# A change to a kernel

A Trainium2 kernel in raw Bass. Each change is traced through the code before it is run; then its result is given, and at the end why.

## The inputs

From the reference program:

~~~python
D_MODEL = 1024
BATCH = 1
SEQ = 256
DEPTH = 2
SSD_HEADS = 16
SSD_HEAD_DIM = 64
D_SSD = SSD_HEADS * SSD_HEAD_DIM
SSD_GROUPS = 2
SSD_STATE = 128
SSD_CONV = 4
SSD_CHUNK = 256
CONV_DIM = D_SSD + 2 * SSD_GROUPS * SSD_STATE
ATT_HEADS = 8
ATT_HEAD_DIM = 128
D_ATT = ATT_HEADS * ATT_HEAD_DIM
IDX_HEADS = 8
IDX_HEAD_DIM = 64
TOPK_MAX = 256
Q_BLOCK = 128
ROPE_THETA = 500000.0
ATT_ROPE_DIM = ATT_HEAD_DIM // 4
IDX_ROPE_DIM = IDX_HEAD_DIM // 4
D_MIX = D_SSD + D_ATT
D_FF = 2816
EPS = 1e-6
MIX_SPLITS = (D_SSD, CONV_DIM, SSD_HEADS, D_ATT, D_ATT, D_ATT,
              IDX_HEADS * IDX_HEAD_DIM, IDX_HEAD_DIM, IDX_HEADS)
SPLIT_POINTS = tuple(int(p) for p in np.cumsum(MIX_SPLITS)[:-1])
D_IN_PROJ = sum(MIX_SPLITS)
GRID_W = 64
CTX_LEN = 256
HEAD_DIM = 64
CONV_W = 512
CONV_K = 31
NA_HEADS = 8
NA_W = NA_HEADS * HEAD_DIM
NA_KH_MAX = 8
NA_KW = 16
NA_QCW = 16
NA_KCW = 32
NA_NCB = GRID_W // NA_QCW
GQA_Q_HEADS = 8
GQA_KV_HEADS = 2
N_BRANCH = 3
NEG = -1e30
def setup_inputs(seed=0):
    out = dict(first_inputs(seed))
    for name, value in second_inputs(seed + 1).items():
        if name != "x":
            out[name + "_2"] = value
    return out
def setup_inputs(seed=0):
    import zlib
    import numpy as np
    out = dict(_drawn_inputs(seed))
    spreads = {}
    factors = {'ssd_norm': 2.9,
     'norm_ffn2': 4.273,
     'final_norm': 2.768,
     'b_mod_2': 4.257,
     'norm1_g_2': 6.229,
     'norm2_g_2': 2.67,
     'conv_b_2': 8.0,
     'conv_ln_g_2': 6.093,
     'conv_ln_b_2': 8.0,
     'na_rpb_2': 8.0,
     'q_norm_g_2': 8.0,
     'k_norm_g_2': 8.0}
    for name, (base, spread) in spreads.items():
        noise = np.random.default_rng([zlib.crc32(name.encode()), seed]).standard_normal(out[name].shape)
        drawn = base * np.exp(spread * noise) if base else spread * noise
        out[name] = jnp.asarray(drawn.astype(out[name].dtype))
    for name, factor in factors.items():
        out[name] = (out[name] * factor).astype(out[name].dtype)
    return out
~~~

## The kernel

This version passes the check below. Parts that the changes do not touch are left out, as marked.

~~~python
from contextlib import ExitStack
import concourse.bass as bass
from concourse import mybir
F32 = mybir.dt.float32
F32R = mybir.dt.float32r
I32 = mybir.dt.int32
ALU = mybir.AluOpType
ACT = mybir.ActivationFunctionType
AX = mybir.AxisListType
P = 128
D = 1024
T = 256
KD = D // P
DEPTH = 2
FF = 2816
# ... lines 16 to 19 left out
SSD_H, SSD_P = 16, 64
# ... lines 21 to 35 left out
GRID = 64
RPB_R, RPB_C = 15, 31
PADC = 128
C2_A, C2_NAQ, C2_NAK, C2_NAV, C2_GQ, C2_GKV, C2_GATE = 0, 1024, 1536, 2048, 2560, 3072, 3328
NW = 6
SLOT = 2048
PC = 256
FF_IN_PIECES = 2 * FF // PC
FF_OUT_PIECES = 12
FF_PIECES = FF_IN_PIECES + FF_OUT_PIECES
NUP = 3
MIX_ORDER = [("xbc", 6), ("dk", 1), ("qidx", 2), ("dkT", 1), ("z", 4), ("qkv", 12)]
MIX_IN_ITEMS = sum(n for _, n in MIX_ORDER)
MIX_IN_PIECES = MIX_IN_ITEMS - 1
DK, DK_KW = 128, 56
MIX_OUT_PIECES = 8
BEFORE_QKV, BEFORE_QKV_PIECES = MIX_IN_ITEMS - 12, MIX_IN_PIECES - 12
MOD_PIECES = 24
MOD_TURNS = MOD_PIECES // 4
MOD_W = 32
THIRDS = 8
FILLED_START = 4
TWO_PI = 6.283185307179586
TP1 = 6.28125
TP2 = 0.0019350051879882812
# ... lines 61 to 68 stand in the diff
    for slot in slots:
# ... lines 70 to 80 stand in the diff
FILLS = mix_fills()
assert len(QKV_AT) == 12 and len(MOD_AT) == MOD_PIECES
def layer_pieces():
    out, item, thirds = [], 0, 0
    def ff(name):
# ... lines 86 to 90 left out
        for i in range(FF_OUT_PIECES):
            out.append((name + "_out", i, item + i // 3 if i % 3 == 2 else ("third", thirds + i // 3 * 2 + i % 3)))
        item += FF_OUT_PIECES // 3
        thirds += THIRDS
    ff("ffn1")
# ... lines 96 to 109 stand in the diff
    return out, item
LAYER1, ITEMS1 = layer_pieces()
PIECES1 = len(LAYER1)
assert ITEMS1 % 2 == 0
MIX_ITEM = FF_IN_PIECES + FF_OUT_PIECES // 3
MIX_PIECE = FF_IN_PIECES + FF_OUT_PIECES
# ... lines 116 to 134 stand in the diff
MIXO_AT_UNITS = (4, 5, 6, 7)
KEYS = (128, 256)
UNIT_KEYS = (slice(0, 128), slice(128, 384))
# ... lines 138 to 141 left out
PAIRS = SSD_H // 2
# ... lines 143 to 152 left out
assert all(sum(n for steps in layer for n in steps if isinstance(n, int)) == KC2 * TAPS2 for layer in LEAD)
# ... lines 154 to 160 left out
    at = -1
    if last:
        at = put(at, "mean", 0, 0, 1)
    at = put(at, "gate", 0, 0, 2)
    at = put(at, "var" if last else "mean", 0, 0, 1)
    at = put(at, "gate", 0, 1, 2)
    if not last:
        at = put(at, "var", 0, 0, 1)
    for n in (2, 3):
        at = put(at, "gate", 0, n, 2)
    for n in range(4):
        at = put(at, "branch", 0, n, 1 if last else 2)
    for n in range(4):
        at = put(at, "gate", 1, n, 4 if not last and n == 3 else 2)
    for n in range(4):
        at = put(at, "branch", 1, n, 1 if last else 2)
    for n in range(4):
        at = put(at, "gate", 2, n, 2 if last and n < 3 else 4)
# ... lines 179 to 181 left out
def woven_items():
    items = []
    for steps in WEAVES:
        at, order = {}, []
        for slot in sorted(steps):
# ... lines 187 to 190 left out
        for i, key in enumerate(order):
# ... lines 192 to 204 left out
    at = 0
# ... lines 206 to 226 left out
class Piece:
    def __init__(self, name, i, layer, end, slot, use, before):
        self.name, self.i, self.layer, self.end = name, i, layer, end
        self.slot, self.use, self.before = slot, use, before
# ... lines 231 to 276 stand in the diff
            mixed += 1
        item = item_end
    return out
PIECES = plan_pieces()
PARAMS = {}
def param_rows():
    at = 0
# ... lines 284 to 292 left out
def program(nc, g, out):
    with ExitStack() as ctx:
        address = {}
        def sb(name, cols, dt=F32):
# ... lines 297 to 300 left out
        ring = sb("ring", NW * SLOT)
# ... lines 302 to 304 left out
        sq_flat = sb("sq", 2 * KD * T)
        sq = sq_flat[:, :].rearrange("p (h c t) -> p h c t", h=2, c=KD)
        R = sb("R", 12288)
        Q = sb("Q", 6144)
        G = sb("G", 3584)
        A2 = sb("A2", 2048)
# ... lines 311 to 324 left out
        def squares_of(nh):
            if nh == 2:
                return sq
            return G[:, 0:KD * T].rearrange("p (h c t) -> p h c t", h=1, c=KD)
        sq_sum = G[:, KD * T:KD * T + 2 * T]
        slots = [ring[:, i * SLOT:(i + 1) * SLOT] for i in range(NW)]
# ... lines 331 to 337 stand in the diff
        h_whole = hT_flat[:, :].rearrange("p (c e t) -> p c e t", c=KD, e=2)[:, :, 1, :]
        hid_pair = over("hid_pair", "R", 0, 2 * KF * T).rearrange("p (c e t) -> p c e t", c=KF, e=2)
        hid_up, hid_low = hid_pair[:, :, 0, :], hid_pair[:, :, 1, :]
        hid_whole = R[:, 0:2 * KF * T].rearrange("p (c e t) -> p c e t", c=KF, e=2)[:, :, 1, :]
# ... lines 342 to 348 left out
        IW = 648
        idxt = R[:, 9264:9264 + 2 * IW].rearrange("p (s n) -> p s n", s=2)
        qiT = R[:, 10560:10560 + 1024].rearrange("p (c t) -> p c t", c=4)
        kiT = R[:, 11584:11584 + T]
        qkv = Q[:, :].rearrange("p (s n) -> p s n", s=2)
# ... lines 354 to 391 left out
        def h2_low(k, first, nh, t0=0, t=T):
# ... lines 393 to 426 left out
        take.at = 0
# ... lines 428 to 439 left out
        r_col = pos_col
# ... lines 441 to 445 left out
        freq_row = angle[:, 7, 0, :]
        root = pT[1]
# ... lines 448 to 454 stand in the diff
            if layer is None:
                return params[:, at:at + 1]
            at += layer * per
            return params[:, at:at + 1]
        landed = [sem(f"weights_landed{i}") for i in range(NW)]
        gemm_filled = sem("gemm_filled")
        pair_free = [sem("pair_free0"), sem("pair_free1")]
# ... lines 462 to 484 left out
        up1_ready, low1_ready, h1_up_ready = (sem(n) for n in ("up1_ready", "low1_ready", "h1_up_ready"))
# ... lines 486 to 529 left out
        class Chain:
# ... lines 531 to 536 left out
            def settle(self):
                if self.n:
                    self.eng.wait_ge(self.sem, (self.base + self.n))
# ... lines 540 to 551 left out
        mod = modraw[:, :].rearrange("p (l c v) -> p l c v", l=DEPTH, v=2)
# ... lines 553 to 566 left out
        def chunk_done(layer, pair_):
            kind, c, qt = pair_
            whole = qt == 1 if layer == DEPTH - 1 else kind.endswith("c")
# ... lines 570 to 575 left out
        def filled(eng, item):
            eng.wait_ge(gemm_filled, (item + (FILLED_START + 1)))
        def evicted(eng, item):
            eng.wait_ge(pair_free[item % 2], (item // 2 + 2))
# ... lines 580 to 584 left out
        def has_landed(eng, pos):
            eng.wait_ge(landed[PIECES[pos].slot], 16 * PIECES[pos].use)
        def ended(eng, end):
            if isinstance(end, tuple):
                eng.wait_ge(third_used, end[1] + (FILLED_START + 1))
            else:
                filled(eng, end)
        def split1_low(eng, pos):
# ... lines 593 to 600 stand in the diff
            eng.tensor_tensor(lowers[piece.slot], slots[piece.slot], uppers2[piece.up].bitcast(F32), ALU.subtract)\
               .then_inc(low2_ready, 1)
        class SplitFFN:
# ... lines 604 to 607 left out
            def width(self, p):
                i = p - FF_IN_PIECES
                return (KF - 2 * KD) * PC if i >= 0 and i % 3 == 2 else SLOT
            def split(self, p):
# ... lines 612 to 618 left out
            def used(self, eng, p):
# ... lines 620 to 624 left out
                else:
                    eng.wait_ge(third_used, (self.n * THIRDS + (FILLED_START + 2 * (i // 3) + i % 3 + 1)))
# ... lines 627 to 640 left out
        for layer in range(DEPTH):
# ... lines 642 to 651 left out
        def _(sp):
# ... lines 653 to 729 left out
        def _(pool):
# ... lines 731 to 811 left out
            for layer in range(DEPTH):
                last = layer == DEPTH - 1
                nT = T if last else 2 * T
                _, item_end = layer2_pieces(item, layer)
                all_evicted(pool, (item))
                pool.memset(cin, 0.0).then_inc(cin_pad, 1)
                def load_bias(n):
# ... lines 819 to 821 left out
                    for rr in range(2):
                        first = (layer * 8 + h) * RPB_R + RPB_R // 2 - (2 * qt + rr)
                        src = bass.AP(rpb_scratch.tensor, first * PADC, [[1, GRID], [PADC, 4], [1, GRID]])
                        dst = bias_na[rr * GRID:(rr + 1) * GRID, n % 2, :].rearrange("p (a b) -> p a b", a=4)
# ... lines 826 to 878 left out
        def _(act):
            act.dma_start(ident[:, :], g["c_ident"]).then_inc(ident_landed, 16)
            for name, first, count, src in param_dmas()[0]:
                act.dma_start(prow[first:first + count, 0, :], src).then_inc(gains_landed, 16)
            for name, first, count, src in param_dmas()[1][0::2]:
                act.dma_start(prow[first % P:first % P + count, first // P, :], src).then_inc(params_landed, 16)
# ... lines 885 to 900 left out
            def item_done(first):
                return lambda i: evicted(act, first + i)
            def split1_up(pos):
                piece = PIECES[pos]
                has_landed(act, pos)
# ... lines 906 to 912 stand in the diff
                if piece.up_before is not None:
                    ended(act, piece.up_before)
                act.activation(uppers2[piece.up], slots[piece.slot], ACT.Copy).then_inc(up2_ready, 1)
# ... lines 916 to 949 left out
            def norm_root(n, to):
                act.wait_ge(ssq_filled, n + 1)
                act.activation(to, M[0][:, 0:T], ACT.Sqrt, bias=eps_col, scale=1.0 / D).then_inc(root_ready, 1)
            def ffn_h(f, chunks):
                for c in chunks:
                    act.wait_ge(h_whole_ready, (f.n - 2 * DEPTH) * KD + c + 1)
                    act.activation(h_up[:, c, :], h_whole[:, c, :], ACT.Copy).then_inc(h_up_ready, 1)
            def half_up(layer, half, whole, n, chunks):
                for c in chunks:
                    act.wait_ge(h_scaled, n * KD + c + 1)
                    act.activation(h2_up[:, half, c, :], whole[:, c, :], ACT.Identity,
                                   bias=mod[:, layer, c, half:half + 1]).then_inc(h2_up_ready, 1)
            def split_up(f, p):
                slot, _ = piece_of(f.pos + p)
# ... lines 964 to 986 left out
            def ffn(f, ahead=None):
# ... lines 988 to 1007 left out
                for p in range(FF_IN_PIECES, FF_PIECES):
# ... lines 1009 to 1034 left out
                    n, third = divmod(p - FF_IN_PIECES, 3)
# ... lines 1036 to 1047 left out
            def glu_gate(it, n, nT):
                filled(act, it)
                act.activation(glu[n % 2][:, 0:nT], pair[it % 2][1][:, 0:nT], ACT.Sigmoid).then_inc(glu_ready, 1)
            def take_item(it, dsts, func=ACT.Copy):
                for n, (dst, src) in enumerate(dsts):
                    ins = act.activation(dst, src, func)
                    if n == len(dsts) - 1:
                        ins.then_inc(pair_free[it % 2], 1)
            def take_tokens(it, dsts):
                for n, (dst, src) in enumerate(dsts):
# ... lines 1058 to 1063 stand in the diff
                return bank[:, :].rearrange("p (s n) -> p s n", s=2)
            def exp_unit(u0, i):
# ... lines 1066 to 1082 left out
            def turn_pair(u0, j):
                for e in range(2):
                    act.wait_ge(pT_filled, u0 + 2 * j + e + 1)
                    act.activation(pT2[e], M[2 + e][:, :], ACT.Copy).then_inc(pT_ready, 1)
            def out_pair(o0, j, dst, n):
                act.wait_ge(o_filled, o0 + j + 1)
                act.activation(dst, M[2][:, 0:n], ACT.Copy).then_inc(o_ready, 1)
            def turn_unit(u0, i):
# ... lines 1091 to 1093 left out
                act.activation(pT[i % 2][:, 0:UNIT_W], M[2][:, 0:UNIT_W], ACT.Copy).then_inc(pT_ready, 1)
            def out_unit(u0, i, dst):
                act.wait_ge(o_filled, (u0 + (i + 1)))
                act.activation(dst, M[3][:, 0:T], ACT.Copy).then_inc(ya_up_ready, 1)
            for l in range(DEPTH):
                items, poss = l * ITEMS1, l * PIECES1
# ... lines 1100 to 1109 left out
                mix = items + MIX_ITEM
                mixp = poss + MIX_PIECE
                split1_up(mixp + 2)
                for i in range(6):
# ... lines 1114 to 1119 left out
                    if i == 1:
                        act.wait_ge(r_col_filled, l + 1)
                        act.activation(r_col, M[1][:, 0:2], ACT.Copy).then_inc(r_col_ready, 1)
                    evicted(act, it)
                    for c in (2 * i, 2 * i + 1):
                        act.activation(xconv[:, c, :], xraw[:, c, 0:T], ACT.Identity, bias=pcol("conv_b", c, l, KC1),
                                       scale=pcol("conv_w", c, l, TAPS1 * KC1)).then_inc(first_tap, 1)
                it = mix + 6
                filled(act, it)
                act.activation(dkT, banks(it)[0][:, 0:T], ACT.Copy).then_inc(dkT_ready, 1)
                act.wait_ge(dkT_ready, l + 1)
                act.sem_inc(pair_free[it % 2], 1)
                split1_up(mixp + 9)
                act.wait_ge(r_col_ready, l + 1)
# ... lines 1134 to 1140 stand in the diff
                dk = banks(it)[0][:, 0:2 * DK].rearrange("p (s n) -> p s n", s=2)
                take_tokens(it, [(idxt[:, :, 512:576], dk[:, :, DK_KW:DK_KW + 64]),
                               (idxt[:, :, 640:648], dk[:, :, DK_KW + 64:DK]), (dtr, dk[:, :, 0:SSD_H])])
# ... lines 1144 to 1148 left out
                for i in range(4):
# ... lines 1150 to 1159 left out
                    for c in range(3 * i, 3 * i + 3):
                        act.wait_ge(conv_ready, (l * KC1 + (c + 1)))
# ... lines 1162 to 1177 stand in the diff
                for u in range(8):
                    take_fills("logit", u - 1)
# ... lines 1180 to 1201 left out
                def y_up(gr):
                    act.wait_ge(ys_whole_ready, 2 * l + gr + 1)
                    c = slice(4 * gr, 4 * gr + 4)
                    act.activation(ys_pair[:, c, 0, :], ysT[:, c, :], ACT.Copy).then_inc(ys_up_ready, 1)
                def qk_turned(j):
                    act.wait_ge(qkT_filled, l * 8 + j + 1)
                    dst = (qT if j < 4 else kT)[:, 2 * (j % 4):2 * (j % 4) + 2, :]
                    act.activation(dst, qk_bank(j)[:, :].rearrange("p (h t) -> p h t", h=2), ACT.Copy)\
                       .then_inc(qkT_ready, 1)
                for i in range(PAIRS):
                    act.wait_ge(seg_ready, l * PAIRS + i + 1)
# ... lines 1213 to 1215 left out
                    if i == PAIRS - 1:
                        root_table()
                        y_root(0)
# ... lines 1219 to 1225 stand in the diff
                y_squares(1)
                for j in range(2, 5):
# ... lines 1228 to 1232 left out
                for i in range(ATT_H + 3):
                    if i == 2:
                        turn_unit(u0, 0)
                    if i < ATT_H:
                        exp_unit(u0, i)
                        take_fills("unit", i)
# ... lines 1239 to 1250 stand in the diff
                        split_up(f, 0)
                        split_up(f, 1)
# ... lines 1253 to 1256 left out
            item, pos, unit, outs_ = ITEM2, PIECE2, UNITS1, UNITS1
# ... lines 1258 to 1262 left out
            def shift(layer):
                for c in range(KD):
                    if c == 4:
                        act.wait_ge(x_ssq_filled, 1)
                        act.activation(x_root, M[0][:, 0:T], ACT.Sqrt, bias=eps_col, scale=1.0 / D).then_inc(x_root_ready, 1)
# ... lines 1268 to 1270 left out
                    act.activation(h2_up[:, 0, c, :], h2_whole[0][:, c, :], ACT.Identity,
                                   bias=mod[:, layer, c, 0:1]).then_inc(h2_up_ready, 1)
            for layer in range(DEPTH):
                last = layer == DEPTH - 1
                nh, nT = (1, T) if last else (2, 2 * T)
                _, item_end = layer2_pieces(item, layer)
# ... lines 1277 to 1501 left out
        def _(pe):
# ... lines 1503 to 1506 left out
            def start_item(it):
                pe.wait_ge(pair_free[it % 2], (it // 2 + 1))
                return pair[it % 2]
            def arrived(pos):
                slot, _ = piece_of(pos)
# ... lines 1512 to 1539 left out
            def split2(pos):
                piece = PIECES[pos]
                pe.wait_ge(low2_ready, piece.n + 1)
                return uppers2[piece.up], lowers[piece.slot]
            def split1(pos):
# ... lines 1545 to 1560 stand in the diff
                for n, (w_, x_) in enumerate(((up, x_up), (up, x_low), (low, x_up))):
                    mm = pe.matmul(out, w_[:, w_cols], x_, start=first and n == 0, stop=last and n == 2)
                return mm
            def form2_b(it, w, x, cols, n_k, nT, first=0, part=0, parts=1, before_k=None, by_bank=False):
                bank = start_item(it) if part == 0 else pair[it % 2]
                order = [(n // n_k, n % n_k) for n in range(2 * n_k)]
                if before_k:
                    order = [(b, k) for k in range(n_k) for b in range(2)]
# ... lines 1569 to 1580 left out
            def form2_a(it, w, n_tiles):
                bank = start_item(it)
                up, low = w
                for s in range(n_tiles):
                    o = bank[s // 2][:, PC * (s % 2):PC * (s % 2 + 1)]
                    t0 = 128 * (s % 2)
                    for k in range(KD):
                        x_up = h2_up[:, s // 2, k, t0:t0 + 128]
                        x_low = h2_low(k, s // 2, 1, t0, 128).rearrange("p a t -> p (a t)")
                        cols = slice(k * PC, (k + 1) * PC)
# ... lines 1591 to 1597 left out
            def ffn(f, h_before, between=None):
                for p in range(FF_IN_PIECES):
# ... lines 1600 to 1604 left out
                    pe.wait_ge(up_ready if p else low_ready, (f.split(p) + 1))
                    up, low = f.upper(p), f.lower(p)
# ... lines 1607 to 1634 left out
                for p in range(FF_IN_PIECES, FF_PIECES):
                    n, third = divmod(p - FF_IN_PIECES, 3)
# ... lines 1637 to 1642 left out
                    up, low = f.upper(p), f.lower(p)
# ... lines 1644 to 1738 left out
            def pair_attention(u0, masked, o0, pairs, s_mm, o_mm, after, steps):
                for i in range(steps):
# ... lines 1741 to 1750 left out
                    kind, c, qt = pairs[j - 1]
# ... lines 1752 to 1761 left out
                    else:
                        pe.wait_ge(pT_ready, u0 + 2 * j)
                        o_mm(kind, c).then_inc(o_filled, 1)
# ... lines 1765 to 1778 left out
            for l in range(DEPTH):
                items, poss, norm = l * ITEMS1, l * PIECES1, l * 3
# ... lines 1781 to 1783 left out
                mix = items + MIX_ITEM
                n = mixed = 0
                for name, count in MIX_ORDER[:-1]:
                    for i in range(count):
                        if name == "dkT":
# ... lines 1789 to 1792 left out
                            mm.then_inc(gemm_filled, 1)
                            n += 1
# ... lines 1795 to 1800 stand in the diff
                            bank = start_item(mix + n)[0]
                            for k in range(KD):
# ... lines 1803 to 1809 stand in the diff
                                pooled_sums(norm + 1)
                            elif n == 1:
                                pe.wait_ge(mix_r_ready, l + 1)
                                for s in range(2):
# ... lines 1814 to 1824 stand in the diff
                    for k in heads or ():
                        form2_b(items + MIXO_ITEM + n, w, x, PC, KD, T, 0, k, KD,
                                lambda k: pe.wait_ge(o_ready, l * ATT_H + k + 1))
                def fill(kind, i):
# ... lines 1829 to 1835 stand in the diff
                            for k in range(KD):
                                j = MOD_W * (k % 4)
                                mm = pe.matmul(bank[j:j + MOD_W, 0:PC], cc[:, k, :], w[:, k * PC:(k + 1) * PC],
                                               start=k < 4, stop=k >= 4)
                            mm.then_inc(gemm_filled, 1)
                        else:
                            evicted(pe, items + FILL_ITEM["mod", 4 * n + 3])
                            if n == 4:
                                pe.wait_ge(yroot_ready, l * 2 + 1)
                            bank = start_item(it)
                            for c in range(8):
                                mm = pe.transpose(bank[c // 4][:, 128 * (c % 4):128 * (c % 4 + 1)],
# ... lines 1848 to 2093 left out
        def _(dve):
# ... lines 2095 to 2422 left out
            for l in range(DEPTH):
                items, poss, norm = l * ITEMS1, l * PIECES1, l * 3
# ... lines 2425 to 2436 left out
                mix = items + MIX_ITEM
                mixp = poss + MIX_PIECE
                def scaled_item(it, dst):
# ... lines 2440 to 2442 left out
                    ins.then_inc(pair_free[it % 2], 1)
# ... lines 2444 to 2481 left out
                for p in (9, 10):
                    split1_low(dve, mixp + p)
                conv(10)
# ... lines 2485 to 2492 stand in the diff
                            continue
                        it = items + FILL_ITEM[what, n]
                        filled(dve, it)
                        for b in range(2):
                            at = l * 96 + 16 * n + 8 * b
                            ins = dve.tensor_reduce(
                                modraw[:, at:at + 8].rearrange("p (c v) -> p c v", v=2),
                                pair[it % 2][b][:, :].rearrange("p (c j v) -> p c v j", c=4, v=MOD_W)[:, :, 0:2, :],
                                AX.X, ALU.add)
                        ins.then_inc(pair_free[it % 2], 1)
# ... lines 2503 to 2513 left out
                                         op1=ALU.mult).then_inc(adt_ready, 1)
                for i in range(4):
# ... lines 2516 to 2523 stand in the diff
                steps = l * 16
                for u in range(8):
                    s = u // 4
                    dve.wait_ge(relu_ready, (l * 8 + (u + 1)))
                    for e in range(2):
# ... lines 2529 to 2531 left out
                        dve.scalar_tensor_tensor(out=score[s], in0=relu_buf[:, u % 2, T * e:T * e + KEYS[s]],
                                                 scalar=wi[:, s, h:h + 1],
                                                 in1=score[s] if h else caus[:, s, 0:KEYS[s]], op0=ALU.mult,
                                                 op1=ALU.add).then_inc(score_step, 1)
# ... lines 2536 to 2543 left out
                dve.tensor_copy(csT[0:PAIRS, :], M[2][0:PAIRS, :]).then_inc(csT_ready, 1)
# ... lines 2545 to 2574 left out
                def y_low(gr):
                    dve.wait_ge(ys_up_ready, 2 * l + gr + 1)
                    c = slice(4 * gr, 4 * gr + 4)
                    dve.tensor_tensor(ys_pair[:, c, 1, :], ysT[:, c, :], ys_pair[:, c, 0, :].bitcast(F32),
                                      ALU.subtract).then_inc(ys_ready, 1)
                for i in range(PAIRS + 2):
# ... lines 2581 to 2608 left out
                    if i >= 2:
                        c = i - 2
                        dve.wait_ge(y_filled, done + c + 1)
                        dve.scalar_tensor_tensor(out=ysT[:, c, :], in0=xconv[:, c, :],
                                                 scalar=dcol[:, l * KD + c:l * KD + c + 1], in1=M[2 + c % 2][:, 0:T],
                                                 op0=ALU.mult, op1=ALU.add).then_inc(y_evicted, 1)
# ... lines 2615 to 2619 left out
                    if i == PAIRS:
                        chain(dve.tensor_scalar(selb, G[:, 1024:1024 + UNIT_W], TAKEN / 2, NEG, ALU.is_gt, ALU.mult))
                        chain.settle()
                        for s in range(2):
# ... lines 2624 to 2633 stand in the diff
                    if i >= 4:
                        dve.wait_ge(ya_up_ready, u0 + i - 3)
                        dve.tensor_tensor(ya_pair[:, i - 4, 1, :], M[3][:, 0:T], ya_pair[:, i - 4, 0, :].bitcast(F32),
                                          ALU.subtract).then_inc(o_ready, 1)
# ... lines 2638 to 2643 left out
                    if 1 <= i < ATT_H + 1:
                        scale_unit(u0, i - 1, chain)
# ... lines 2646 to 2657 stand in the diff
                    if i == 2:
                        split_low(f, 0)
                    residual(items + (MIXO_ITEM + 4 + i), 1, [0], lambda m, hf: 1.0, i, i == 3)
# ... lines 2661 to 2667 stand in the diff
                split_low(f, 2)
                ffn(f, lambda m, hf: 0.5)
                assert chain.n == DVE_CHAIN1, chain.n
            chain = Chain(dve, dve_done, (DVE_START + DEPTH * DVE_CHAIN1))
            item, unit, bias_n = ITEM2, UNITS1, 0
            glu0, pos = 0, PIECE2
            n_norm = 3 * DEPTH + 1
            for layer in range(DEPTH):
# ... lines 2676 to 2704 left out
                def tap(c, k):
                    if k:
                        dve.wait_ge(dve_done, chain.base + taps_at[c, k - 1])
                    src = bass.AP(R, 4096 + c * cin_pitch + k, [[12288, P], [HALO + T, nh], [1, T]])
                    dst = cout[:, c, 0:nT].rearrange("p (h t) -> p h t", h=nh)
# ... lines 2710 to 2929 left out
~~~

## The check

Each version is built for the chip and then run in the instruction-level simulator with its race detector on. The run must end, and the outputs must be finite and agree with the reference within bounds. A version can fail by a data race, a semaphore race, a deadlock, NaN or inf, wrong values, a read of memory that it has not written, or a refusal by the build. The simulator fills memory that was never written with NaN and refuses most reads of bytes that still belong to an earlier tile.

## Change 1, to the kernel above

~~~diff
--- before.py
+++ after.py
@@ -61,8 +61,11 @@
 TP3 = TWO_PI - TP1 - TP2
 ROUND = 12582912.0
 QKV_AT = [("logit", 2), ("logit", 5)] + [("head", i) for i in (0, 1, 2, 4, 5, 6, 8, 10, 12, 14)]
-MOD_AT = [("logit", u) for u in (0, 1, 3, 4, 6, 7)] + [("head", i) for i in range(SSD_H)] + [("unit", 0), ("unit", 1)]
-LAST_TURN_AT = ("unit", 3)
+MOD_AT = [("logit", u) for u in (0, 1, 3, 4, 6, 7)] + [("head", i) for i in (0, 1, 3, 5) + tuple(range(7, SSD_H))] + \
+    [("unit", u) for u in (0, 1, 2, 3, 3)]
+LAST_TURN_AT = ("unit", 4)
+QKV_AHEAD = 1.5
+MIXO_AFTER = ("mod", 16)
 def mix_fills():
     out = {}
     slots = [("logit", u) for u in range(8)] + [("head", i) for i in range(SSD_H)] + [("unit", i) for i in range(ATT_H)]
@@ -70,11 +73,11 @@
         fills = out.setdefault(slot, [])
         if slot in QKV_AT:
             fills.append(("qkv", QKV_AT.index(slot)))
-        if slot in MOD_AT:
-            n = MOD_AT.index(slot)
-            fills.append(("mod", n))
-            if n >= 4 and n % 4 == 1:
-                fills.append(("turn", n // 4 - 1))
+        for n in range(MOD_PIECES):
+            if MOD_AT[n] == slot:
+                fills.append(("mod", n))
+                if n >= 4 and n % 4 == 1:
+                    fills.append(("turn", n // 4 - 1))
         if slot == LAST_TURN_AT:
             fills.append(("turn", MOD_TURNS - 1))
     return out
@@ -96,14 +99,19 @@
     for name, n in MIX_ORDER[:-1]:
         for i in range(n):
             if name != "dkT":
-                out.append((name, i, item))
+                out.append((name, i, item + 1 - i if name == "qidx" else item))
             item += 1
-    for fills in FILLS.values():
-        for what, i in fills:
-            if what != "turn":
-                out.append((what, i, item))
-            item += 1
-    for i in range(MIX_OUT_PIECES):
+    item_of = {fill: item + n for n, fill in enumerate(fill for fills in FILLS.values() for fill in fills)}
+    item += len(item_of)
+    queued = []
+    for (what, i), at in item_of.items():
+        if what == "mod":
+            queued.append((at, what, i, at))
+        elif what == "qkv":
+            queued.append((item_of[what, i // 2 * 2] - QKV_AHEAD + 0.1 * (i % 2), what, i, item_of[what, i | 1]))
+    queued.append((item_of[MIXO_AFTER] + 0.05, "mix_out", 0, item))
+    out += [piece for _, *piece in sorted(queued)]
+    for i in range(1, MIX_OUT_PIECES):
         out.append(("mix_out", i, item + i))
     item += MIX_OUT_PIECES
     ff("ffn2")
@@ -116,19 +124,18 @@
 MIXO_ITEM = MIX_ITEM + MIX_IN_ITEMS + MOD_PIECES + MOD_TURNS
 MIXO_PIECE = MIX_PIECE + MIX_IN_PIECES + MOD_PIECES
 def fill_tables():
-    item_of, piece_of_fill = {}, {}
-    item, piece = MIX_ITEM + BEFORE_QKV, MIX_PIECE + BEFORE_QKV_PIECES
+    item_of, item = {}, MIX_ITEM + BEFORE_QKV
     for fills in FILLS.values():
         for fill in fills:
             item_of[fill] = item
             item += 1
-            if fill[0] != "turn":
-                piece_of_fill[fill] = piece
-                piece += 1
-    assert item == MIXO_ITEM and piece == MIXO_PIECE
-    return item_of, piece_of_fill
+    assert item == MIXO_ITEM
+    return item_of, {(name, i): n for n, (name, i, _) in enumerate(LAYER1) if name in ("qkv", "mod", "mix_out")}
 FILL_ITEM, FILL_PIECE = fill_tables()
-assert FILL_ITEM["turn", 4] > FILL_ITEM["mod", 19] > FILL_ITEM["turn", 3] + 1
+YS_ITEM = max(FILL_ITEM[fill] for slot, fills in FILLS.items() for fill in fills
+              if slot[0] == "logit" or slot[0] == "head" and slot[1] < SSD_H - 2)
+assert all(item - YS_ITEM > 7 or item + 1 < YS_ITEM or (item - YS_ITEM) % 2 for (what, _), item in FILL_ITEM.items()
+           if what == "turn")
 FF2_ITEM, FF2_PIECE = MIXO_ITEM + MIX_OUT_PIECES, MIXO_PIECE + MIX_OUT_PIECES
 PROJ2 = [("glu", 4), ("gkv", 1), ("gq", 2), ("nak", 2), ("naq", 2), ("nav", 2)]
 BRANCH2 = ["a", "b", "c"]
@@ -231,46 +238,63 @@
         self.n, self.up, self.up_before, self.width = None, None, None, SLOT
 MIX2_SLOTS = 3
 MIXO_UPPERS = (4, 3, 0)
+QIDX_UPPERS = ((3, 0), (1, 2))
+Z_UPPERS = ((1, 2, 0, 1), (0, 3, 1, 0))
+QKV_UPPERS = (5, 3, 1, 2, 6, 7, 1, 2, 6, 7, 1, 2)
+SHARED_UPPERS = {4: (4, 6, 7), 6: (6, 4), 7: (7, 4)}
 MIX2_PIECES = sum(n for _, n in PROJ2) + 6 * len(BRANCH2) + 4
 def plan_pieces():
     out, held, uses, mixed, mixed1 = [], {}, [0] * NW, 0, 0
-    up_held, turn = {}, 0
+    up_held, released = {}, list(range(-NW, 0))
     def add(name, i, layer, end, slot):
         uses[slot] += 2 if name in ("glu", "branch_c", "dk") else 1
         out.append(Piece(name, i, layer, end, slot, uses[slot], held.get(slot)))
         held[slot] = end
     for l in range(DEPTH):
+        second = None
         for n, (name, i, end) in enumerate(LAYER1):
-            add(name, i, l, ("third", end[1] + l * 2 * THIRDS) if isinstance(end, tuple) else end + l * ITEMS1,
-                len(out) % NW)
+            first_out = FF_IN_PIECES if n < FF_PIECES else FF2_ITEM + FF_IN_PIECES
+            at = l * ITEMS1 + (first_out + i // 3 + 0.3 * (i % 3) - 0.7 if isinstance(end, tuple) else end)
+            slot = min(range(NW), key=lambda k: released[k])
+            if name in ("qkv", "qidx"):
+                if i % 2 == 0:
+                    slot, second = sorted(sorted(range(NW), key=lambda k: released[k])[:2])
+                else:
+                    slot = second
+            released[slot] = at
+            add(name, i, l, ("third", end[1] + l * 2 * THIRDS) if isinstance(end, tuple) else end + l * ITEMS1, slot)
             piece = out[-1]
             if name == "mod":
                 continue
             if name.startswith("ffn"):
                 p = n if n < FF_PIECES else n - FF2_PIECE
                 up = ((2 * l + (n >= FF_PIECES)) * FF_PIECES + p) % NUP
+            elif name in ("qidx", "z"):
+                up = (QIDX_UPPERS if name == "qidx" else Z_UPPERS)[l][i]
             elif name == "qkv":
-                up = min((1, 2), key=lambda r: up_held[r][0])
+                up = QKV_UPPERS[i]
             elif name == "mix_out":
                 up = MIXO_UPPERS[i % 3]
             else:
                 up = ((2 * l + 1) * FF_PIECES + n - MIX_PIECE) % NUP
                 piece.width = KD * (DK if name == "dk" else PC)
-            turn += 1
             if not name.startswith("ffn"):
-                piece.n, piece.up, piece.up_before = mixed1, up, up_held.get(up, (0, None))[1]
+                _, piece.up_before = max((up_held.get(k, (-1, None)) for k in SHARED_UPPERS.get(up, (up,))),
+                                         key=lambda pair_: pair_[0])
+                piece.n, piece.up = mixed1, up
                 mixed1 += 1
-            up_held[up] = (turn, piece.end)
+            up_held[up] = (at, piece.end)
     item = DEPTH * ITEMS1
+    order, begun = sorted(range(NW), key=lambda k: released[k]), len(out)
     for layer in range(DEPTH):
         pieces, item_end = layer2_pieces(item, layer)
-        split, base = 0, len(out) % NW
+        split, base = 0, (len(out) - begun) % NW
         for n, (name, i, end) in enumerate(pieces):
             if n >= MIX2_PIECES:
-                add(name, i, layer, end, len(out) % NW)
+                add(name, i, layer, end, order[(len(out) - begun) % NW])
                 continue
-            add(name, i, layer, end, (base + n % MIX2_SLOTS) % NW)
-            up = (base + MIX2_SLOTS + split % MIX2_SLOTS) % NW
+            add(name, i, layer, end, order[(base + n % MIX2_SLOTS) % NW])
+            up = order[(base + MIX2_SLOTS + split % MIX2_SLOTS) % NW]
             out[-1].n, out[-1].up, out[-1].up_before = mixed, up, held.get(up)
             held[up] = end
             split += 1
@@ -331,7 +355,17 @@
         def over(name, place, start, cols):
             return nc.alloc_sbuf_tensor_at(name, [P, cols], F32R, offset=address[place] + 4 * start)[:, :]
         uppers = [over("upper0", "Q", 0, SLOT), over("upper1", "sq", 0, SLOT), over("upper2", "sq", SLOT, SLOT)]
-        uppers1 = uppers + [over("upper3", "R", 7216, SLOT), over("upper4", "R", 9264, SLOT)]
+        uppers1 = uppers + [over("upper3", "R", 7216, SLOT), over("upper4", "R", 9264, SLOT), over("upper5", "R", 0, SLOT)]
+        whole = (address["A2"] - address["sq"]) // 4
+        over_uppers = nc.alloc_sbuf_tensor_at("over_uppers", [P, whole], F32R, offset=address["sq"])
+        over_ring = nc.alloc_sbuf_tensor_at("over_ring", [P, NW * SLOT], F32R, offset=address["ring"])
+        col = {name: (address[name] - address["sq"]) // 4 for name in ("sq", "R", "Q", "G")}
+        UPPER_HALVES = [(col["Q"], col["Q"] + 1024), (col["sq"], col["sq"] + 1024), (col["sq"] + 2048, col["sq"] + 3072),
+                        (col["R"] + 7216, col["R"] + 8240), (col["R"] + 9264, col["R"] + 10288), (col["R"], col["R"] + 1024),
+                        (col["R"] + 5168, col["R"] + 9264), (col["R"] + 10288, col["G"])]
+        uppers1 += [bass.AP(over_uppers, first, [[whole, P], [then - first, 2], [1, 1024]]) for first, then in UPPER_HALVES[6:]]
+        def in_halves(ap, up):
+            return ap.rearrange("p (a n) -> p a n", a=2) if up >= 6 else ap
         lowers = [over(f"lower{i}", "ring", i * SLOT, SLOT) for i in range(NW)]
         h_pair = over("h_pair", "hT", 0, 2 * KD * T).rearrange("p (c e t) -> p c e t", c=KD, e=2)
         h_up, h_low = h_pair[:, :, 0, :], h_pair[:, :, 1, :]
@@ -448,7 +482,7 @@
         psum = [ctx.enter_context(nc.psum_tensor(f"bank{i}", [P, 512], F32)) for i in range(8)]
         pair = [(psum[0], psum[1]), (psum[2], psum[3])]
         M = psum[4:8]
-        yssq = [pair[FILL_ITEM["mod", 19] % 2][1][:, 0:T], M[2][:, 0:T]]
+        yssq = [pair[YS_ITEM % 2][1][:, 0:T], M[2][:, 0:T]]
         rpb_scratch = nc.dram_tensor("rpb_scratch", (DEPTH * 8 * RPB_R, PADC), F32, kind="Internal").ap()
         def pcol(name, i=0, layer=None, per=0):
             at = PARAMS[name][0] + i
@@ -593,8 +627,9 @@
             piece = PIECES[pos]
             eng.wait_ge(up1_ready, piece.n + 1)
             w = piece.width
-            eng.tensor_tensor(lowers[piece.slot][:, 0:w], slots[piece.slot][:, 0:w],
-                              uppers1[piece.up][:, 0:w].bitcast(F32), ALU.subtract).then_inc(low1_ready, 1)
+            low, weight = [in_halves(of[piece.slot][:, 0:w], piece.up) for of in (lowers, slots)]
+            up = uppers1[piece.up] if piece.up >= 6 else uppers1[piece.up][:, 0:w]
+            eng.tensor_tensor(low, weight, up.bitcast(F32), ALU.subtract).then_inc(low1_ready, 1)
         def split2_low(eng, pos):
             piece = PIECES[pos]
             eng.wait_ge(up2_ready, piece.n + 1)
@@ -906,7 +941,8 @@
                 if piece.up_before is not None:
                     ended(act, piece.up_before)
                 w = piece.width
-                act.activation(uppers1[piece.up][:, 0:w], slots[piece.slot][:, 0:w], ACT.Copy).then_inc(up1_ready, 1)
+                up = uppers1[piece.up] if piece.up >= 6 else uppers1[piece.up][:, 0:w]
+                act.activation(up, in_halves(slots[piece.slot][:, 0:w], piece.up), ACT.Copy).then_inc(up1_ready, 1)
             def split2_up(pos):
                 piece = PIECES[pos]
                 has_landed(act, pos)
@@ -1058,6 +1094,8 @@
                     for s in range(2):
                         ins = act.activation(dst[:, s, :], src[:, s, :], ACT.Identity, scale=r_col[:, s:s + 1])
                 ins.then_inc(pair_free[it % 2], 1)
+            def take_half(it, dst, s):
+                act.activation(dst, pair[it % 2][0][:, :], ACT.Identity, scale=r_col[:, s:s + 1]).then_inc(pair_free[it % 2], 1)
             def banks(it):
                 return pair[it % 2]
             def token_halves(bank):
@@ -1134,7 +1172,7 @@
                 for i in range(2):
                     it = mix + (7 + i)
                     filled(act, it)
-                    take_tokens(it, [(idxt[:, :, PC * i:PC * (i + 1)], token_halves(banks(it)[0]))])
+                    take_half(it, idxt[:, i, 0:2 * PC], i)
                     split1_up(mixp + 10 + i)
                 it = mix + 9
                 filled(act, it)
@@ -1162,16 +1200,16 @@
                         act.activation(xconv[:, c, :], xconv[:, c, :], ACT.Silu).then_inc(xconv_ready, 1)
                     if i == 0:
                         split1_up(mixp + 12)
-                    elif i == 2:
-                        split1_up(poss + FILL_PIECE["qkv", 0])
+                    elif i >= 2:
+                        split1_up(poss + FILL_PIECE["qkv", i - 2])
                 def take_fills(kind, i):
                     for what, n in FILLS.get((kind, i), ()):
                         it = items + FILL_ITEM[what, n]
-                        if what == "qkv" and n + 1 < len(QKV_AT):
-                            split1_up(poss + FILL_PIECE[what, n + 1])
+                        if what == "qkv" and n + 2 < len(QKV_AT):
+                            split1_up(poss + FILL_PIECE[what, n + 2])
                         filled(act, it)
                         if what == "qkv":
-                            take_tokens(it, [(qkv[:, :, PC * n:PC * (n + 1)], token_halves(banks(it)[0]))])
+                            take_half(it, qkv[:, n % 2, 2 * PC * (n // 2):2 * PC * (n // 2 + 1)], n % 2)
                         elif what == "mod":
                             take_item(it, [(mod_rows[n // 4 % 2][:, PC * (n % 4):PC * (n % 4 + 1)],
                                             banks(it)[0][:, 0:PC])])
@@ -1219,7 +1257,7 @@
                     for e in range(2):
                         take_fills("head", 2 * i + e)
                         if (i, e) == (PAIRS - 1, 0):
-                            split1_up(poss + MIXO_PIECE)
+                            split1_up(poss + FILL_PIECE["mix_out", 0])
                 y_up(0)
                 qk_turned(0)
                 qk_turned(1)
@@ -1239,12 +1277,12 @@
                     if i == 0:
                         y_up(1)
                     elif 4 <= i < ATT_H + 2:
-                        split1_up(poss + MIXO_PIECE + i - 3)
+                        split1_up(poss + FILL_PIECE["mix_out", i - 3])
                     if 3 <= i < ATT_H + 2:
                         turn_unit(u0, i - 2)
                     if i >= 3:
                         out_unit(u0, i - 3, ya_pair[:, i - 3, 0, :])
-                split1_up(poss + MIXO_PIECE + 7)
+                split1_up(poss + FILL_PIECE["mix_out", 7])
                 f = deferred[2 * l + 1]
                 for i in range(4):
                     if i == 2:
@@ -1545,16 +1583,19 @@
                 piece = PIECES[pos]
                 pe.wait_ge(low1_ready, piece.n + 1)
                 return uppers1[piece.up], lowers[piece.slot]
-            def form1_a(it, w, cols):
-                bank = start_item(it)
-                up, low = w
-                for s in range(2):
-                    o, tokens = bank[0][:, cols * s:cols * (s + 1)], slice(128 * s, 128 * (s + 1))
-                    for k in range(KD):
-                        c = slice(k * cols, (k + 1) * cols)
-                        for n, (x_, w_) in enumerate(((h_up, up), (h_low, up), (h_up, low))):
-                            mm = pe.matmul(o, x_[:, k, tokens], w_[:, c], start=k == 0 and n == 0,
-                                           stop=k == KD - 1 and n == 2)
+            def two_at(span, cols, a, b):
+                return bass.AP(span, a, [[cols, P], [b - a, 2], [1, PC]])
+            def form1_a(it, first, s):
+                bank = start_item(it)[0]
+                a, b = PIECES[first], PIECES[first + 1]
+                pe.wait_ge(low1_ready, b.n + 1)
+                tokens = slice(128 * s, 128 * (s + 1))
+                for k in range(KD):
+                    at_a, at_b = [UPPER_HALVES[p.up][k // 4] + PC * (k % 4) for p in (a, b)]
+                    up = two_at(over_uppers, whole, at_a, at_b)
+                    low = two_at(over_ring, NW * SLOT, a.slot * SLOT + PC * k, b.slot * SLOT + PC * k)
+                    for n, (x_, w_) in enumerate(((h_up, up), (h_low, up), (h_up, low))):
+                        mm = pe.matmul(bank[:, :], x_[:, k, tokens], w_, start=k == 0 and n == 0, stop=k == KD - 1 and n == 2)
                 mm.then_inc(gemm_filled, 1)
             def products3(out, w, w_cols, x, first, last):
                 (up, low), (x_up, x_low) = w, x
@@ -1795,6 +1836,11 @@
                             continue
                         if (name, i) == ("z", count - 1):
                             turn_index(l)
+                        if name == "qidx":
+                            form1_a(mix + n, poss + MIX_PIECE + mixed - i, i)
+                            mixed += 1
+                            n += 1
+                            continue
                         w = split1(poss + (MIX_PIECE + mixed))
                         mixed += 1
                         if name == "dk":
@@ -1803,7 +1849,7 @@
                                 mm = products3(bank[:, 0:T], w, slice(DK * k, DK * (k + 1)), (h_up[:, k, :], h_low[:, k, :]),
                                                k == 0, k == KD - 1)
                             mm.then_inc(gemm_filled, 1)
-                        elif name in ("xbc", "z"):
+                        else:
                             form2_b(mix + n, w, lambda k: (h_up[:, k, :], h_low[:, k, :]), PC, KD, T,
                                    before_k=(lambda k: pe.wait_ge(h_ready, (norm + 1) * KD + k + 1)) if n == 0 else None)
                             if n == 0:
@@ -1814,11 +1860,9 @@
                                     mm = pe.matmul(M[1][:, s:s + 1], root[:, 128 * s:128 * (s + 1)], ident[:, 0:1],
                                                    start=True, stop=True)
                                 mm.then_inc(r_col_filled, 1)
-                        else:
-                            form1_a(mix + n, w, PC)
                         n += 1
                 def mixer_output(n, src, heads=None):
-                    w = split1(poss + MIXO_PIECE + n)
+                    w = split1(poss + FILL_PIECE["mix_out", n])
                     x = lambda k: (src[:, k, 0, :], src[:, k, 1, :])
                     if heads is None:
                         form2_b(items + MIXO_ITEM + n, w, x, PC, KD, T, by_bank=n == MIX_OUT_PIECES - 1)
@@ -1829,7 +1873,7 @@
                     for what, n in FILLS.get((kind, i), ()):
                         it = items + FILL_ITEM[what, n]
                         if what == "qkv":
-                            form1_a(it, split1(poss + FILL_PIECE[what, n]), PC)
+                            form1_a(it, poss + FILL_PIECE[what, n // 2 * 2], n % 2)
                         elif what == "mod":
                             w = arrived(poss + FILL_PIECE[what, n])
                             bank = start_item(it)[0]
@@ -2485,8 +2529,8 @@
                 split1_low(dve, mixp + 11)
                 def qkv_ahead(kind, i):
                     for what, n in FILLS.get((kind, i), ()):
-                        if what == "qkv" and n + 1 < len(QKV_AT):
-                            split1_low(dve, poss + FILL_PIECE[what, n + 1])
+                        if what == "qkv" and n + 2 < len(QKV_AT):
+                            split1_low(dve, poss + FILL_PIECE[what, n + 2])
                 def turned_mod(kind, i):
                     for what, n in FILLS.get((kind, i), ()):
                         if what != "turn":
@@ -2516,8 +2560,8 @@
                     scaled_item(mix + 10 + i, lambda b: zT[:, 2 * i + b, :])
                     if i == 0:
                         split1_low(dve, mixp + 12)
-                    elif i == 2:
-                        split1_low(dve, poss + FILL_PIECE["qkv", 0])
+                    elif i >= 2:
+                        split1_low(dve, poss + FILL_PIECE["qkv", i - 2])
                 all_evicted(dve, mix + BEFORE_QKV)
                 chain(dve.tensor_scalar(wi, idxt[:, :, 640:648], 8 ** -0.5, None, ALU.mult))
                 chain.settle()
@@ -2624,10 +2668,11 @@
                             own = selb[:, 256 * s:256 * s + 128]
                             chain(dve.tensor_tensor(own, own, caus[:, s, 128 * s:128 * (s + 1)], ALU.min))
                         chain.settle()
-                        turned_mod("head", 2 * PAIRS - 1)
+                        for e in range(2):
+                            turned_mod("head", 2 * (PAIRS - 1) + e)
                 gate_y(PAIRS - 1)
                 y_low(0)
-                split1_low(dve, poss + MIXO_PIECE)
+                split1_low(dve, poss + FILL_PIECE["mix_out", 0])
                 y_factor(1)
                 u0 = l * ATT_H
                 for i in range(ATT_H + 4):
@@ -2646,12 +2691,12 @@
                     if i == 2:
                         y_low(1)
                     elif 4 <= i < ATT_H + 1:
-                        split1_low(dve, poss + MIXO_PIECE + i - 3)
+                        split1_low(dve, poss + FILL_PIECE["mix_out", i - 3])
                     turned_mod("unit", i - 1)
                     if i - 1 in MIXO_AT_UNITS[:-1]:
                         n = MIXO_AT_UNITS.index(i - 1)
                         residual(items + (MIXO_ITEM + n), 1, [0], lambda m, hf: 1.0, n)
-                split1_low(dve, poss + MIXO_PIECE + 6)
+                split1_low(dve, poss + FILL_PIECE["mix_out", 6])
                 assert MIXO_AT_UNITS[-1] < ATT_H
                 f = deferred[2 * l + 1]
                 for i in range(4):
@@ -2661,7 +2706,7 @@
                     if i:
                         gained_low(f, i - 1)
                     else:
-                        split1_low(dve, poss + MIXO_PIECE + 7)
+                        split1_low(dve, poss + FILL_PIECE["mix_out", 7])
                     if i == 2:
                         split_low(f, 1)
                 gained_low(f, 3)
~~~

### Trace

1. The hunks in order.
   - Fill tables: `MOD_AT` is thinned over heads and five mods move to units. `LAST_TURN_AT` becomes unit 4, and a slot may hold several mods.
   - `layer_pieces` and `fill_tables`: pieces are queued by a sort key. `qidx` and `qkv` pieces become pairs that end together, and `mix_out` 0 comes early.
   - `YS_ITEM` selects the PSUM bank of `yssq[0]`.
   - `plan_pieces`: ring slots are chosen by the earliest `released`, and pair slots are sorted by index. Uppers come from tables, with `SHARED_UPPERS` covering aliases.
   - New uppers 5, 6 and 7 lie over R and G; `over_uppers` and `over_ring` are tensors of their own, placed by `alloc_sbuf_tensor_at`.
   - Splits use `in_halves`; `take_half` evicts one 512-wide bank.
   - `form1_a` reads two pieces per matmul.
   - ACT and DVE split qkv two fills ahead instead of one, and `mix_out` lookups use `FILL_PIECE`.
   - DVE calls `turned_mod` for both last heads.

2. Fill items, relative to the first fill. `MOD_AT` has 6 + 13 + 5 = 24 entries, so the assertion holds. The walk gives m0=0, m1=1, q0=2, m2=3, m3=4, q1=5, m4=6, m5=7, t0=8, q2=9, m6=10, q3=11, m7=12, q4=13, m8=14, q5=15, q6=16, m9=17, t1=18, q7=19, m10=20, q8=21, m11=22, m12=23, q9=24, m13=25, t2=26, m14=27, q10=28, m15=29, m16=30, q11=31, m17=32, t3=33, m18=34, m19=35, m20=36, m21=37, t4=38, m22=39, m23=40, t5=41. That is 42 items, which agrees with `MIXO_ITEM`.

3. Is `yssq[0]` overwritten? `YS_ITEM` is 30. Turns at 33 (odd distance), 38 (distance 8) and 41 satisfy the assertion, and t2 at 26 lies before. Items 32, 34 and 36 are mods, which write `start_item(it)[0]`, bank 0 only. Closed by `bank = start_item(it)[0]` for the mods, and by `pe.wait_ge(yroot_ready, l * 2 + 1)` for the turn at 38.

4. Are the operands of `form1_a` legal? The output `bank[:, :]` is 512 fp32, one 2 KiB bank, the limit the Trainium skill states for one matmul. The moving pattern is [pitch, 128], [b−a, 2], [1, 256], so partitions come from dim 0. For uppers (6, 7) the step is 5120 in the first half. For (3, 0) it is 5072 if R and Q are adjacent. Ring steps are at most 5 × 2048 = 10240. All fit.

5. Do the uppers collide with each other? q6 on upper 1 waits for q2's end, item 11, while its split comes at item 13. `mix_out` 0 on upper 4 takes the latest of 4, 6 and 7, which is item 24, and splits at head 14. Both close by `up_before`. Much of what else occupies R 0, R 5168 and G 0 is declared in omitted lines, so that stays open.

6. Do the split counters keep order? Queue keys are q0 0.5, q2 7.5, q4 11.5, q6 14.5, q8 19.5, q10 26.5 and `mix_out` 0 30.05. The qkv pieces appear 0 to 11, then `mix_out` 0. ACT and DVE split q0 and q1 in the z loop, then n+2, in the same order.

7. Ring slots, layer 0. FFN release values rise steadily (out-pieces give 21.3, 21.6, 22, …), assuming the omitted in-piece lines end one piece per item, as `MIX_ITEM` implies. Assignment is then round robin: piece 34, xbc0, gets slot 4; xbc1 to xbc5 get 5, 0, 1, 2, 3; dk gets 4. qidx takes {0, 5} and z0 to z3 take 1, 2, 3, 4. Then m0 gets 0, q0 1, q1 5, m1 2, m2 3, m3 4, m4 0, m5 2. The earliest two for q2 and q3 are slots 3 (ends 3) and 4 (ends 4). Sorted, q2 takes slot 3 behind m2, and q3 takes slot 4.

8. Can ACT split q2 in time in layer 0? At fill q0, item 2, ACT runs `split1_up(poss + FILL_PIECE[what, n + 2])` before `filled(act, it)` and before `take_half`. q2 needs m2 finished, item 3. `start_item(3)` needs only item 1 evicted, which ACT has done. So layer 0 proceeds here, but with no margin: a dependence on item 4 would need item 2 evicted.

9. The rest of layer 0. q6 and q7 get 3, 4; q8 0, q9 1; m10 5, m11 2, m12 3, m13 4; q10 2 behind m11. At item 21 ACT splits q10, which needs item 22. That needs only item 20 evicted, so it proceeds too. Onward: q11 5, m14 3, m15 0, m16 1, `mix_out` 0 4, m17 3, m18 0, m19 1, m20 2, m21 5, m22 3, m23 0. `mix_out` 1 to 7 then take 1, 2, 5, 3, 0, 4, 1. Final release values are slot 2:44, 5:45, 3:46, 0:47, 4:48, 1:49.

10. Layer 1. The rotation is now 2, 5, 3, 0, 4, 1. ffn2 and the next ffn1 are 68 pieces, and 68 mod 6 = 2, so xbc0 gets slot 3. xbc1 to xbc5 get 0, 4, 1, 2, 5 and dk gets 3. qidx takes {0, 4}; z0 to z3 take 1, 2, 5, 3. m0 gets 0, q0 and q1 get 1 and 4, m1 2, m2 5, m3 3, m4 0, m5 2. The two earliest are slot 5 (m2, ends 3) and slot 3 (m3, ends 4). The code says `slot, second = sorted(sorted(range(NW), key=...)[:2])`, so index order wins: q2 takes slot 3 behind m3, and q3 takes slot 5.

11. Does that close a cycle? At layer 1's item 2, ACT enters `split1_up` for q2, whose `has_landed(act, pos)` waits for the load into slot 3. That load must follow `before`, m3's end, item 4; the SP lines are omitted, but loading earlier would overwrite weights PE has yet to use. PE produces item 4 with `bank = start_item(it)[0]`, which waits for `pair_free[it % 2]` at `it // 2 + 1`. That value is reached only when item 2, of the same parity, is evicted. Its eviction is ACT's own `take_half`, later in the same pass behind the blocked split. ACT waits on the load, the load on PE, PE on ACT. No other engine evicts a qkv item, so no schedule escapes.

12. Remaining places. The `turned_mod` calls for heads 5 and 10 are in omitted lines and cannot be judged. `mix_out` 6 reuses slot 4 after `mix_out` 0, and `mix_out` 7 reuses slot 1 after `mix_out` 1; both have earlier units to run in.

13. Weighing. The step 11 cycle follows from printed code plus a rising FFN release order, and is met in layer 1's logits on every schedule. Possible overlaps under the new uppers rest on unseen layout and rank below it. The forecast is a hang: ACT, the weight load and PE wait on each other.

Verdict before the run: it deadlocks (chance of passing: 7 in 100).

### Result

The version read memory that it had not written, or went out of bounds.

~~~text
RuntimeError: Attempt to read data for sbuf tensor over_uppers_55 (id: 34) accessed memory that's potentially conflicting with
  - upper0_49 (line 356, 
~~~

## Trying a fix

The message, cut after `line 356, `, says that a read through `over_uppers_55` (id 34) meets bytes held by `upper0_49`; 356 is the `return` in `over`, which allocates upper0. ACT writes qidx 1's upper through that tensor (`QIDX_UPPERS[0]` is (3, 0)); the change's `form1_a` reads the same bytes through `over_uppers`, likely in layer 0's qidx. The address is right but the owner wrong. `over_ring` repeats the slip against `lower0` to `lower5`. Writer and reader must share one tensor, so uppers and lowers become slices of the two spans, leaving the paired matmuls whole.

Step 11's hidden cycle remains: layer 1's q2 waits for item 4 before evicting item 2. Splitting each pair at the preceding odd fill, on ACT and DVE, breaks it and keeps ring steps positive.

~~~diff
--- before.py
+++ after.py
@@ -355,6 +355,4 @@
         def over(name, place, start, cols):
             return nc.alloc_sbuf_tensor_at(name, [P, cols], F32R, offset=address[place] + 4 * start)[:, :]
-        uppers = [over("upper0", "Q", 0, SLOT), over("upper1", "sq", 0, SLOT), over("upper2", "sq", SLOT, SLOT)]
-        uppers1 = uppers + [over("upper3", "R", 7216, SLOT), over("upper4", "R", 9264, SLOT), over("upper5", "R", 0, SLOT)]
         whole = (address["A2"] - address["sq"]) // 4
         over_uppers = nc.alloc_sbuf_tensor_at("over_uppers", [P, whole], F32R, offset=address["sq"])
@@ -364,8 +362,10 @@
                         (col["R"] + 7216, col["R"] + 8240), (col["R"] + 9264, col["R"] + 10288), (col["R"], col["R"] + 1024),
                         (col["R"] + 5168, col["R"] + 9264), (col["R"] + 10288, col["G"])]
+        uppers1 = [over_uppers[:, first:first + SLOT] for first, _ in UPPER_HALVES[:6]]
+        uppers = uppers1[:NUP]
         uppers1 += [bass.AP(over_uppers, first, [[whole, P], [then - first, 2], [1, 1024]]) for first, then in UPPER_HALVES[6:]]
         def in_halves(ap, up):
             return ap.rearrange("p (a n) -> p a n", a=2) if up >= 6 else ap
-        lowers = [over(f"lower{i}", "ring", i * SLOT, SLOT) for i in range(NW)]
+        lowers = [over_ring[:, i * SLOT:(i + 1) * SLOT] for i in range(NW)]
         h_pair = over("h_pair", "hT", 0, 2 * KD * T).rearrange("p (c e t) -> p c e t", c=KD, e=2)
         h_up, h_low = h_pair[:, :, 0, :], h_pair[:, :, 1, :]
@@ -1206,5 +1206,6 @@
                     for what, n in FILLS.get((kind, i), ()):
                         it = items + FILL_ITEM[what, n]
-                        if what == "qkv" and n + 2 < len(QKV_AT):
+                        if what == "qkv" and n % 2 and n + 2 < len(QKV_AT):
+                            split1_up(poss + FILL_PIECE[what, n + 1])
                             split1_up(poss + FILL_PIECE[what, n + 2])
                         filled(act, it)
@@ -2530,5 +2531,6 @@
                 def qkv_ahead(kind, i):
                     for what, n in FILLS.get((kind, i), ()):
-                        if what == "qkv" and n + 2 < len(QKV_AT):
+                        if what == "qkv" and n % 2 and n + 2 < len(QKV_AT):
+                            split1_low(dve, poss + FILL_PIECE[what, n + 1])
                             split1_low(dve, poss + FILL_PIECE[what, n + 2])
                 def turned_mod(kind, i):
~~~

Every split now writes through the span that `form1_a` reads, at unchanged addresses. Pairs from q2 on are split at items 5, 11, 15, 19 and 24; layer 1's q2 and q3 then need only items 4 and 3. Split order and semaphore counts stay equal. Risks are a check that covers the gap between a stepped read's halves, omitted users of the old tensors, and uppers 5 to 7 over unseen occupants of R and G. A pass is somewhat more likely than not. Chance of passing: 64 in 100.

The patched version passed the check.

The pass confirms that the name mismatch is gone. For that fault the patch only quiets the check: addresses, bytes and waits are as before, and it was not run on a chip. "Splitting each pair at the preceding odd fill" holds from q2 on; q0 and q1 still split in the z loop. The moved splits give up one qkv fill of lead for the even pieces from q2 on, and no run tested them alone.

## Why change 1 failed

The deciding rule is the simulator's: SBUF bytes belong to the tensor that last wrote them, and most reads under another name, those of `form1_a`'s matmuls among them, are refused. Before the change `form1_a` took its operands from `split1`, the same entries of `uppers1` and `lowers` that the splits wrote. For this fault only the checker objects: ACT increments `up1_ready`, DVE then `low1_ready`, and PE waits for `b.n + 1`, so the right bytes were already ordered.

The trace in hindsight. Step 4 passed the operands of `form1_a` on bank size, dim 0 and step width only: "All fit." It did not ask which tensor had written the bytes. Step 5 asked only what shares bytes with the uppers, not through which tensor those bytes are read. The printed `over("upper0", "Q", 0, SLOT)` beside `two_at(over_uppers, whole, at_a, at_b)` showed two names for one address. Step 1's "five mods move to units" counts two that stood at units before; three are new there.

Step 13 forecast a cycle "met in layer 1's logits on every schedule", but the run stopped with the read error first, so the forecast of a hang was wrong even if the cycle is real. Recounting steps 7 to 11 gives the same slots, so the cycle stands on the printed lines, given the stated assumption on FFN ends and that the load waits for `before`. The patched version moved the splits together with the renaming, so neither run shows whether the cycle would have been met.

To carry over. When a change reads existing buffers through a new overlapping tensor, check for each operand which allocated tensor wrote those bytes last, since this simulator refuses most reads through another one even when address and semaphores are right.
